# A change to a kernel

A Trainium2 kernel in raw Bass. Each change is traced through the code before it is run; then its result is given, and at the end why.

## The inputs

From the reference program:

~~~python
D_MODEL = 1024
BATCH = 1
SEQ = 1024
DEPTH = 1
N_MEM = 256
MLA_HEADS = 8
MLA_NOPE = 64
MLA_ROPE = 32
MLA_V = 64
MLA_Q_RANK = 256
MLA_KV_RANK = 128
MLA_WIDTH = MLA_HEADS * MLA_V
RET_HEADS = 4
RET_DK = 128
RET_DV = 128
RET_CHUNK = 128
RET_WIDTH = RET_HEADS * RET_DV
X_HEADS = 4
X_HEAD_DIM = D_MODEL // X_HEADS
D_FF = 2816
CONV_W = 3
Q_BLOCK = 128
ROPE_THETA = 10000.0
EPS = 1e-6
IN_WIDTH = MLA_Q_RANK + MLA_KV_RANK + MLA_ROPE + 2 * RET_HEADS * RET_DK + 2 * RET_WIDTH + 2 * D_MODEL
kernel_name = "hybrid_mla_retention_gated_block"
_drawn_inputs = setup_inputs
def setup_inputs(seed: int = 0) -> dict:
    key = jax.random.key(seed)
    ks = jax.random.split(key, 32)
    f32 = jnp.float32
    L = DEPTH
    def w(k, shape, fan_in):
        return jax.random.normal(k, shape, f32) * (fan_in ** -0.5)
    def gain(k, shape):
        return 1.0 + 0.05 * jax.random.normal(k, shape, f32)
    x = jax.random.normal(ks[0], (BATCH, SEQ, D_MODEL), f32)
    mem = jax.random.normal(ks[1], (BATCH, N_MEM, D_MODEL), f32)
    positions = jnp.broadcast_to(jnp.arange(SEQ, dtype=jnp.int32)[None, :], (BATCH, SEQ))
    return {
        "x": x,
        "mem": mem,
        "positions": positions,
        "g_mix": gain(ks[2], (L, D_MODEL)),
        "w_in": w(ks[3], (L, D_MODEL, IN_WIDTH), D_MODEL),
        "b_gate": 0.01 * jax.random.normal(ks[4], (L, 2 * D_MODEL), f32),
        "g_q_lat": gain(ks[5], (L, MLA_Q_RANK)),
        "w_uq": w(ks[6], (L, MLA_Q_RANK, MLA_HEADS * (MLA_NOPE + MLA_ROPE)), MLA_Q_RANK),
        "g_kv_lat": gain(ks[7], (L, MLA_KV_RANK)),
        "w_ukv": w(ks[8], (L, MLA_KV_RANK, MLA_HEADS * (MLA_NOPE + MLA_V)), MLA_KV_RANK),
        "w_proj_mla": w(ks[9], (L, MLA_WIDTH, D_MODEL), MLA_WIDTH),
        "g_ret": gain(ks[10], (L, RET_WIDTH)),
        "w_proj_ret": w(ks[11], (L, RET_WIDTH, D_MODEL), RET_WIDTH),
        "w_out": w(ks[12], (L, D_MODEL, D_MODEL), D_MODEL),
        "g_cross": gain(ks[13], (L, D_MODEL)),
        "g_mem": gain(ks[14], (L, D_MODEL)),
        "w_xq": w(ks[15], (L, D_MODEL, D_MODEL), D_MODEL),
        "w_xkv": w(ks[16], (L, D_MODEL, 2 * D_MODEL), D_MODEL),
        "w_xo": w(ks[17], (L, D_MODEL, D_MODEL), D_MODEL),
        "g_ffn": gain(ks[18], (L, D_MODEL)),
        "w_up": w(ks[19], (L, D_MODEL, 2 * D_FF), D_MODEL),
        "w_conv": w(ks[20], (L, CONV_W, 2 * D_FF), CONV_W),
        "b_conv": 0.01 * jax.random.normal(ks[21], (L, 2 * D_FF), f32),
        "w_down": w(ks[22], (L, D_FF, D_MODEL), D_FF),
        "g_final": gain(ks[23], (D_MODEL,)),
    }
def setup_inputs(seed=0):
    import zlib
    import numpy as np
    out = dict(_drawn_inputs(seed))
    spreads = {}
    factors = {'b_gate': 8.0,
     'g_q_lat': 8.0,
     'g_kv_lat': 8.0,
     'g_ret': 3.153,
     'g_cross': 8.0,
     'g_mem': 6.977,
     'b_conv': 51.949,
     'g_ffn': 8.0}
    for name, (base, spread) in spreads.items():
        noise = np.random.default_rng([zlib.crc32(name.encode()), seed]).standard_normal(out[name].shape)
        drawn = base * np.exp(spread * noise) if base else spread * noise
        out[name] = __import__('jax').numpy.asarray(drawn.astype(out[name].dtype))
    for name, factor in factors.items():
        out[name] = (out[name] * factor).astype(out[name].dtype)
    return out
~~~

## The kernel

This version passes the check below. Parts that the changes do not touch are left out, as marked.

~~~python
import numpy as np
import concourse.bass as bass
from concourse import mybir
from contextlib import ExitStack
D = 1024
T = 1024
P = 128
H2 = 512
KB = D // P
NT = T // P
CH = H2 // P
NMEM = 256
MB = NMEM // P
RH = 4
RDK = 128
MH = 8
NOPE, ROPE, DV = 64, 32, 64
QK = NOPE + ROPE
QR, KVR = 256, 128
# ... lines 20 to 22 left out
FB = FF // P
# ... lines 24 to 27 left out
UNITS = [(h, i) for h in range(MH) for i in QORDER]
PIECE0 = [sum(i // CH + 1 for _, i in UNITS[:w]) for w in range(len(UNITS) + 1)]
BANK0 = [("aux", 0, n) for n in range(4)]
for _w in range(1, len(UNITS) + 1):
    if _w < len(UNITS) and _w % NT in AUX_AT and _w // NT + 1 < MH:
        BANK0.append(("aux", _w // NT + 1, AUX_AT[_w % NT]))
    if _w % CH == 0:
        BANK0.append(("sum", _w // CH - 1))
# ... lines 36 to 42 stand in the diff
C_RQ = C_KR + ROPE
C_RK, C_RV, C_RG = C_RQ + RH * RDK, C_RQ + 2 * RH * RDK, C_RQ + 3 * RH * RDK
C_GA = C_RQ + 4 * RH * RDK
C_GR = C_GA + D
def starts(sizes):
    at, n = {}, 0
    for name, size in sizes:
        at[name] = n
        n += size
    return at, n
SLAB0, FF_SLAB0 = starts((("xkv", 2 * KB), ("ret", 4 * RH), ("ga", KB), ("gr", 2 * KB), ("lat", 4), ("mla", 4), ("mix", KB // 2),
                          ("out", KB), ("xq", KB), ("xo", KB)))
NSLAB = FF_SLAB0 + sum(2 * g + KB for g in FGROUPS)
# ... lines 56 to 62 stand in the diff
VA11, VS2, VS1, VS3, VA12, VS4, VA22 = range(7)
NV = 7
# ... lines 65 to 84 left out
def build(nc, x, mem, pos, slabs, small, const, out):
    f32, f32r, i32 = mybir.dt.float32, mybir.dt.float32r, mybir.dt.int32
    ALU, ACT, AX = mybir.AluOpType, mybir.ActivationFunctionType, mybir.AxisListType
    ds = bass.ds
    ctx = ExitStack()
    def place(kb, specs):
        with ExitStack() as st:
            if kb:
                st.enter_context(nc.sbuf_tensor(f"below_{specs[0][0]}", [P, int(kb * 256)], f32))
            return [st.enter_context(nc.sbuf_tensor(n, s, f32r if r else f32)) for n, s, r in specs]
    def at_least(eng, s, v):
        if not (isinstance(v, int) and v <= 0):
            eng.wait_ge(s, v)
# ... lines 98 to 100 left out
    with ctx:
# ... lines 102 to 122 left out
        amax, aneg, asum, ainv = (sb(n, [P, 2, CH]) for n in ("amax", "aneg", "asum", "ainv"))
        sb("line_up_tiles", [P, 80])
        ps = ctx.enter_context(nc.psum_tensor("ps", [P, 8, H2], f32))
        uh, ul = place(0, [("uh", [P, KB, T], 1), ("ul", [P, KB, T], 1)])
        xs, ang, kk, junk = place(64, [("xs", [P, NT, D], 0), ("ang", [P, NT, NF], 0), ("kk", [P, NT, NF], 0),
                                       ("junk", [P, D], 0)])
        yth, ytl = place(64, [("yth", [P, RH, T], 1), ("ytl", [P, RH, T], 1)])
# ... lines 130 to 138 left out
        cqh, cql, ckh, ckl, kbh, kbl, lz, lsq, lr, lrq, zkr, krow, kr1, kr2 = place(64, [
            ("cqh", [P, QB, T], 1), ("cql", [P, QB, T], 1), ("ckh", [P, T], 1), ("ckl", [P, T], 1),
            ("kbh", [P, 2, T], 1), ("kbl", [P, 2, T], 1),
            ("lz", [P, 3, T], 0), ("lsq", [P, T], 0), ("lr", [P, T], 0), ("lrq", [P, NT, 2], 0),
            ("zkr", [ROPE, T], 0), ("krow", [P, NT, QK], 0), ("kr1", [P, NT, ROPE], 0),
            ("kr2", [P, NT, ROPE], 0)])
        vrh, vrl, qrow, qr1, qr2 = place(0, [("vrh", [P, NT, MH * DV], 1), ("vrl", [P, NT, MH * DV], 1),
                                             ("qrow", [P, NT, MH * QK], 0), ("qr1", [P, MH, ROPE], 0),
                                             ("qr2", [P, MH, ROPE], 0)])
        mqh, mql, p0h = place(64, [("mqh", [P, 2, H2], 1), ("mql", [P, 2, H2], 1), ("p0h", [P, CH, H2], 1)])
        (p0l,) = place(56, [("p0l", [P, CH, H2], 1)])
# ... lines 150 to 157 stand in the diff
                                        ("g1h", [P, KB, H2], 1), ("g1l", [P, KB, H2], 1)])
        acc, rbc, sq, ach, acl = place(128, [("acc", [P, 2, H2], 0), ("rbc", [P, 2, H2], 0), ("sq", [P, 2, H2], 0),
# ... lines 160 to 162 left out
        (mrow,) = place(0, [("mrow", [P, MB, D], 0)])
# ... lines 164 to 193 left out
        ident = cn[:, CN0["ident"]:CN0["ident"] + P]
# ... lines 195 to 201 left out
        def blk(t, i, lo=0, hi=T):
# ... lines 203 to 207 left out
        def half(b):
            return slice(b * H2, (b + 1) * H2)
        s_ga = nc.dram_tensor("s_ga", (KB, P, T), f32, kind="Internal").ap()
        s_mr = nc.dram_tensor("s_mr", (KB, P, T), f32, kind="Internal").ap()
        s_h = nc.dram_tensor("s_h", (KB, P, T), f32, kind="Internal").ap()
# ... lines 213 to 218 stand in the diff
            return t[i] if isinstance(i, int) else t[ds(i, 1)].rearrange("a p n -> (a p) n")
        S = {}
        for name in ("ld0 ld1 w_hi w_kv_hi w_ready w_used par done0 done1 free0 free1 "
                     "x_ld0 x_ld1 x_ld2 x_ld3 x_ld4 x_ld6 x_sq x_std x_rs x_row xT_t xT_hi xT_lo "
                     "cst angs sins "
                     "rows_qk rot_t rot t_qk qk_hi qk_lo kr_hi kr_lo rows_v v_hi v_lo s_t s_m s_hi s_lo kv_t r_st gn_rc "
# ... lines 225 to 231 stand in the diff
                     "xa_s xa_m xa_n xa_e xa_r xa_p xa_t xa_h xa_l xa_o xo_h xo_l "
                     "v_ready p_done f_v f_a f_w f_s f_p x_b x_t ld_a22 o_y out_st0 out_st1").split():
            S[name] = sem(name)
        d_done, d_free = (S["done0"], S["done1"]), (S["free0"], S["free1"])
        block = ctx.enter_context(nc.Block())
        @block.sync
        def _(sp):
            def value_slab(s):
                c, i = divmod(s - KB, SLOTS)
# ... lines 241 to 244 left out
            for r in range(MB):
                sp.dma_start(mrow[:, r, :], mem[r * P:(r + 1) * P, :]).then_inc(S["mm_ld"], 16)
# ... lines 247 to 316 left out
            for g, G in enumerate(FGROUPS):
                last = g == len(FGROUPS) - 1
                for m in range(G if last else KB):
# ... lines 320 to 323 left out
                    at = UP_AT[g] + 2 * G
# ... lines 325 to 337 left out
        def _(pool):
# ... lines 339 to 396 left out
            def round_of(i, extra=None):
                first, last = isinstance(i, int) and i == 0, isinstance(i, int) and i == FB - 1
# ... lines 399 to 434 left out
        def _(pe):
            def mm3(o, lh, ll, rh, rl, start, stop, freed=0, extra=None):
                l = pe.matmul(o, lh, rh, start=start, stop=False)
                if freed:
                    l.then_inc(S["w_used"], freed)
                if extra:
                    extra()
                pe.matmul(o, lh, rl, start=False, stop=False)
                return pe.matmul(o, ll, rh, start=False, stop=stop)
            def wslot(j, k, n=P, at=0, width=None):
# ... lines 445 to 451 stand in the diff
                    at_least(pe, d_free[b], u)
# ... lines 453 to 459 stand in the diff
                        between[b]()
            def dense_late(j, s, u, nk, act, ready):
                pe.wait_ge(S["w_ready"], s + 1)
                for ks in (range(nk - 1), (nk - 1,)):
                    for b in range(2):
                        for k in ks:
                            if k == 0:
                                pe.wait_ge(d_free[b], u)
                            ready(k, b)
                            l = mm3(ps[:, b, :], *wslot(j, k), *act(k, b), k == 0, k == nk - 1, int(b == k == 0))
                        if nk - 1 in ks:
                            l.then_inc(d_done[b], 1)
            def of(h, l):
                return lambda k, b: (h[:, k, half(b)], l[:, k, half(b)])
            pe.wait_ge(S["par"], 48)
            pe.wait_ge(S["mm_n"], MB)
# ... lines 476 to 481 left out
            def key_block(m):
# ... lines 483 to 485 left out
                for k in range(KB):
                    if m == 0:
                        pe.wait_ge(S["mm_lo"], k + 1)
                    l = mm3(ps[:, b, 0:NMEM], *wslot(m % SLOTS, k), mth[:, k, :], mtl[:, k, :], k == 0, k == KB - 1,
                            freed=int(k == 0 and m > 0))
# ... lines 491 to 560 left out
            def outs(h, u):
# ... lines 562 to 565 left out
                for j in range(CH):
                    c = slice(j * P, (j + 1) * P)
                    mm3(ps[:, 6, c], sh[:, c], sl[:, c], vh[:, c], vl[:, c], True, False)
                    l = mm3(ps[:, 6, c], qth[:, c], qtl[:, c], rsh[:, c], rsl[:, c], False, True)
                l.then_inc(S["y_t"], 1)
            def back_y(h, u):
                w = 2 * h + u
                pe.wait_ge(S["yn_done"], w + 1)
                at_least(pe, S["yg_done"], w)
# ... lines 575 to 580 stand in the diff
                new = (lambda f, u: None) if last else (lambda f, u: f(h, u))
                return (
# ... lines 583 to 588 left out
            for j, pair in enumerate(between(0)):
                dense(j, SLAB0["ret"] + j, USE0["ret"] + j, KB, of(uh, ul), between=pair,
                      ready=(None if j else u_ready))
            with pe.Fori(1, RH) as h:
                for j, pair in enumerate(between(h)):
# ... lines 594 to 610 stand in the diff
            ones2 = cn[:, CN0["ones"]:CN0["ones"] + 2]
            pe.wait_ge(d_free[1], USE0["lat"] + 3)
# ... lines 613 to 625 left out
            for j in range(QB):
                pe.wait_ge(S["w_ready"], SLAB0["mla"] + j + 1)
            HW = MH // 2 * QK
            for t in range(NT):
                for b in range(2):
                    pe.wait_ge(d_free[b], USE0["qrow"] + t)
                    for k in range(QB):
                        l = mm3(ps[:, b, 0:HW], cqh[:, k, t * P:(t + 1) * P], cql[:, k, t * P:(t + 1) * P],
                                wh[:, k, b * HW:(b + 1) * HW], wl[:, k, b * HW:(b + 1) * HW], k == 0, k == QB - 1,
                                freed=int(t == b == k == 0))
# ... lines 636 to 669 left out
            def m_scores(w):
# ... lines 671 to 678 left out
                for c in range(i // CH + 1):
                    n = min(CH, i + 1 - c * CH) * P
                    bank = 2 + 2 * (w % 2) + c
# ... lines 682 to 688 left out
            def m_turn(w):
                i = UNITS[w][1]
                pe.wait_ge(S["m_exp"], w + 1)
                for n in range(i // CH + 1):
# ... lines 693 to 697 left out
                    l.then_inc(S["m_ptt"], 1)
            def m_pv(g):
                h, b = divmod(g, 2)
                pe.wait_ge(S["m_ptl"], PIECE0[CH * (g + 1)])
# ... lines 702 to 704 left out
                else:
                    pe.wait_ge(S["aux_lo"], USE_OF["sum", g - 1] + 1)
# ... lines 707 to 715 left out
                for c in range(1, CH * (b + 1)):
# ... lines 717 to 728 stand in the diff
            m_scores(0)
            m_scores(1)
# ... lines 731 to 736 stand in the diff
                    m_scores(w + 2)
# ... lines 738 to 759 stand in the diff
                dense(j, SLAB0["out"] + j, USE0["out"] + j, KB, of(mih, mil))
            with pe.Fori(1, KB // 4) as i:
                for j in range(4):
                    dense(j, SLAB0["out"] + 4 * i + j, USE0["out"] + 4 * i + j, KB, of(mih, mil))
# ... lines 764 to 776 left out
            def first_dense(n, s, u, act_):
                def ready(k, b):
# ... lines 779 to 786 left out
            def query_half(m, b):
# ... lines 788 to 791 left out
                for k in range(KB):
                    l = mm3(ps[:, b, :], *wslot(m % SLOTS, k), gh[:, k, :], gl[:, k, :], k == 0, k == KB - 1,
                            freed=int(b == k == 0))
# ... lines 795 to 824 left out
            def cross_half(b, ks):
# ... lines 826 to 829 left out
                for k in ks:
                    pe.wait_ge(S["xo_l"], 2 * (k // 2 * 2 + b) + k % 2 + 1)
                    l = mm3(ps[:, b, :], *wslot(0, k), xqh[:, k, half(b)], xql[:, k, half(b)], k == 0, k == KB - 1,
                            freed=int(b == k == 0))
# ... lines 834 to 972 left out
        def _(act):
            def copy(o, i, **kw):
                return act.activation(o, i, ACT.Copy, **kw)
# ... lines 976 to 1109 left out
            with act.Fori(1, RH) as h:
                order(h, lambda j, b: evac(h, j, b))
            def gate_a(m, b, p):
                act.wait_ge(d_done[b], USE0["ga"] + m + 1)
                if b == 0 and m >= 2:
                    act.wait_ge(S[f"g_st{p}"], 16 * (m // 2))
                act.activation(sig[:, p, half(b)], ps[:, b, :], ACT.Sigmoid,
                               bias=smc("b_gate", m)).then_inc(d_free[b], 1)
                if b == 1:
# ... lines 1119 to 1128 stand in the diff
                for p in range(2):
                    m = 2 * i + p
                    for b in range(2):
                        act.wait_ge(d_done[b], USE0["gr"] + 2 * m + 1)
                        if not first:
                            act.wait_ge(d_free[b], USE0["gr"] + 2 * m - 2)
# ... lines 1135 to 1140 stand in the diff
            gate_r(0, True)
            with act.Fori(1, KB // 2) as i:
# ... lines 1143 to 1145 left out
            for j in range(4):
                for b in range(2):
                    act.wait_ge(d_done[b], USE0["lat"] + j + 1)
# ... lines 1149 to 1157 left out
            act.activation(lrq[:, :, :], ps[:, 2, 0:2 * NT].rearrange("p (t c) -> p t c", c=2), ACT.Sqrt,
                           scale=1.0 / QR, bias=cnc("eps")).then_inc(S["l_std"], 1)
# ... lines 1160 to 1166 stand in the diff
                    act.wait_ge(d_done[b], USE0["qrow"] + t + 1)
                    copy(qrow[:, t, b * HW:(b + 1) * HW], ps[:, b, 0:HW], scale=lrq[:, t, 0:1]).then_inc(
# ... lines 1169 to 1173 left out
            R = slice(NOPE, QK)
# ... lines 1175 to 1178 left out
            for t in range(NT):
                act.wait_ge(d_done[t % 2], USE0["vrow"] + t // 2 + 1)
                copy(vrh[:, t, :], ps[:, t % 2, :]).then_inc(S["v_evh"], 1)
            def aux_hi(h, n):
                act.wait_ge(S["aux_t"], USE_OF["aux", h, n] + 1)
                b = n % 2
                if n < 2:
                    copy(kbh[0:NOPE, h % 2, half(b)], ps[0:NOPE, 0, :]).then_inc(S["aux_hi"], 1)
                else:
                    copy(mqh[0:QK, b, :], ps[0:QK, 0, :]).then_inc(S["aux_hi"], 1)
            def m_sum(g):
                h, b = divmod(g, 2)
                r = slice(h % 2 * DV, (h % 2 + 1) * DV)
                act.wait_ge(S["aux_t"], USE_OF["sum", g] + 1)
                copy(oT[r, h // 2, half(b)], ps[r, 0, :]).then_inc(S["aux_hi"], 1)
            def o_hi(fb, b):
                act.wait_ge(S["aux_lo"], USE_OF["sum", 4 * fb + 2 + b] + 1)
                copy(oth[:, fb, half(b)], oT[:, fb, half(b)]).then_inc(S["o_hi"], 1)
            def s2(w):
                c = 2 + 2 * (w % 2)
                return ps[:, c:c + 2, :].rearrange("p a n -> p (a n)")
# ... lines 1200 to 1209 stand in the diff
                for n in range(i // CH + 1):
                    q = PIECE0[w] + n
                    c0, c1 = CH * n, min(CH * (n + 1), i + 1)
                    act.wait_ge(S["m_ptt"], q + 1)
                    copy((p1h if g % 2 else p0h)[:, c0:c1, i % CH * P:(i % CH + 1) * P],
                         ps[:, 6 + q % 2, 0:(c1 - c0) * P].rearrange("p (a n) -> p a n", n=P)).then_inc(
                        S["m_pth"], 1)
            for n in range(4):
                aux_hi(0, n)
            NW = len(UNITS)
            m_exp(0)
            for w in range(NW):
                h, r = divmod(w, NT)
                if w > CH and w % CH == 1:
                    m_sum(w // CH - 1)
                m_pth(w)
                if w + 1 < NW:
                    m_exp(w + 1)
                if r in AUX_AT and h + 1 < MH:
# ... lines 1229 to 1258 stand in the diff
            def square(n, m, b, u, h_, sq_, gh=None, gname=None):
                act.wait_ge(d_free[b], u + m + 1)
# ... lines 1261 to 1264 left out
                if gh is not None and b == 0:
                    copy(blk(gh, m, 0, H2), blk(h_, m, 0, H2), scale=smc(gname, m)).then_inc(S["o_gh"], 1)
# ... lines 1267 to 1269 left out
            def rms(n):
                act.wait_ge(S["ss_t"], n + 1)
                act.activation(rsm[:, :, :], ps[:, 2, 0:2 * NT].rearrange("p (t c) -> p t c", c=2), ACT.Sqrt,
                               scale=1.0 / D, bias=cnc("eps")).then_inc(S["ss_s"], 1)
# ... lines 1274 to 1302 left out
            def xa_exp(v):
                act.wait_ge(S["xa_n"], v + 1)
                at_least(act, S["xa_t"], v - 1)
                for t in range(CH):
                    c = (t % 2) * NMEM
                    l = act.activation(pr[:, v % 2, t, :], ps[:, 2 + t // 2, c:c + NMEM], ACT.Exp, scale=XD ** -0.5,
                                       bias=aneg[:, v % 2, t:t + 1], accum_out=asum[:, v % 2, t:t + 1])
# ... lines 1310 to 1347 left out
            def v_hi(n, v):
                src, sem_, at = {VA11: (raw[:, 0, half(0)], "ld0", LD0), VA12: (raw[:, 0, half(1)], "ld0", LD0),
# ... lines 1350 to 1363 left out
            def scaled(k):
# ... lines 1365 to 1368 left out
                copy(hF[:, k + CH, H2:T] if k < 3 else bb3[:, :], hF[:, k + CH, H2:T],
                     scale=smc("g_ffn", k + CH)).then_inc(S["x_b"], 1)
# ... lines 1371 to 1533 left out
        def _(dve):
            def lo(o, full, h_):
                return dve.tensor_tensor(o, full, h_.bitcast(f32), ALU.subtract)
# ... lines 1537 to 1579 left out
            def x_rows(b):
                c = slice(CH * b, CH * (b + 1))
                dve.wait_ge(S["x_std"], b + 2)
                dve.reciprocal(rst_x[:, c], rst_x[:, c]).then_inc(S["x_rs"], 1)
                dve.wait_ge(S["x_rs"], b + 2)
                for t in range(CH * b, CH * (b + 1)):
                    dve.tensor_scalar(xs[:, t, :], xs[:, t, :], rst_x[:, t:t + 1], None, ALU.mult).then_inc(
                        S["x_row"], 1)
# ... lines 1588 to 1728 left out
            def mul_r(i, first):
                for p in range(2):
                    m = 2 * i + p
                    for b in range(2):
                        dve.wait_ge(d_done[b], USE0["gr"] + 2 * m + 2)
# ... lines 1734 to 1744 left out
            for n in range(2 * QB):
                j, b = divmod(n, 2)
                dve.wait_ge(S["l_e"], n + 1)
                stt(cql[:, j, half(b)], ps[:, b, :], smc("g_q_lat", j), cqh[:, j, half(b)].bitcast(f32), ALU.mult,
# ... lines 1749 to 1757 stand in the diff
            dve.wait_ge(S["k_row"], 1)
            co, si = cosT[:, :, R64:NF], sinT[:, :, R64:NF]
# ... lines 1760 to 1768 left out
            dve.tensor_tensor(krow[:, :, NOPE + R16:QK], k1[:, :, 1, :], k2[:, :, 1, :], ALU.add).then_inc(
                S["k_r2"], 2)
            for t in range(NT):
# ... lines 1772 to 1778 left out
                dve.tensor_tensor(qr1[:, :, 0:R16], x1, co, ALU.mult).then_inc(S["q_r1"], 1)
                dve.tensor_tensor(qr1[:, :, R16:ROPE], x2, co, ALU.mult).then_inc(S["q_r1"], 1)
                dve.tensor_tensor(qr2[:, :, 0:R16], x2, si, ALU.mult).then_inc(S["q_r1"], 1)
                dve.tensor_tensor(qr2[:, :, R16:ROPE], x1, si, ALU.mult).then_inc(S["q_r1"], 1)
                dve.wait_ge(S["q_r1"], 4 * t + 4)
                dve.tensor_tensor(x1, qr1[:, :, 0:R16], qr2[:, :, 0:R16], ALU.subtract)
                dve.tensor_tensor(x2, qr1[:, :, R16:ROPE], qr2[:, :, R16:ROPE], ALU.add).then_inc(S["q_rope"], 1)
                if t == 2:
                    for b in range(2):
                        dve.wait_ge(S["l_hi"], b + 1)
                        lo(ckl[:, half(b)], lz[:, QB, half(b)], ckh[:, half(b)]).then_inc(S["l_lo"], 1)
            R = slice(NOPE, QK)
            for b in range(2):
                dve.wait_ge(S["k_hi"], 2 * b + 2)
                for p in range(2):
                    lo(kbl[R, p, half(b)], ps[R, 6 + b, :], kbh[R, p, half(b)]).then_inc(S["k_lo"], 1)
            for t in range(NT):
                dve.wait_ge(S["v_evh"], t + 1)
                lo(vrl[:, t, :], ps[:, t % 2, :], vrh[:, t, :]).then_inc(d_free[t % 2], 1)
            def aux_lo(h, n):
                dve.wait_ge(S["aux_hi"], USE_OF["aux", h, n] + 1)
                b = n % 2
                r = slice(0, NOPE) if n < 2 else slice(0, QK)
                if n < 2:
                    lo(kbl[r, h % 2, half(b)], ps[r, 0, :], kbh[r, h % 2, half(b)]).then_inc(S["aux_lo"], 1)
                else:
                    lo(mql[r, b, :], ps[r, 0, :], mqh[r, b, :]).then_inc(S["aux_lo"], 1)
            def o_lo(fb, b):
                dve.wait_ge(S["o_hi"], 2 * fb + b + 1)
                lo(otl[:, fb, half(b)], oT[:, fb, half(b)], oth[:, fb, half(b)]).then_inc(S["o_lo"], 1)
            def m_max(w):
# ... lines 1810 to 1821 stand in the diff
                    q = PIECE0[w] + n
                    c0, c1 = CH * n, min(CH * (n + 1), i + 1)
                    at = (slice(None), slice(c0, c1), slice(i % CH * P, (i % CH + 1) * P))
                    dve.wait_ge(S["m_pth"], q + 1)
# ... lines 1826 to 1835 stand in the diff
                o = oT[r, h // 2, half(b)]
                dve.wait_ge(S["m_pv"], g + 1)
                dve.wait_ge(S["aux_hi"], USE_OF["sum", g] + 1)
                dve.tensor_tensor(o, ps[r, 1, :], o, ALU.mult).then_inc(S["aux_lo"], 1)
            for n in range(4):
                aux_lo(0, n)
# ... lines 1842 to 1848 stand in the diff
                    m_out(w // CH - 1)
                m_ptl(w)
                if r in AUX_AT and h + 1 < MH:
# ... lines 1852 to 1877 stand in the diff
                    hb = blk(h_, m, b * H2, (b + 1) * H2)
                    dve.tensor_tensor(hb, ps[:, b, :], res(b), ALU.add).then_inc(d_free[b], 1)
# ... lines 1880 to 1886 left out
                    dve.tensor_tensor(acc_[:, b, :], acc_[:, b, :], sq_[:, b, :], ALU.add).then_inc(S["o_ac"], 1)
            def acc_lo(n, acc_, ach_, acl_):
                dve.wait_ge(S["ac_h"], n + 1)
                lo(acl_[:, :, :], acc_[:, :, :], ach_[:, :, :]).then_inc(S["ac_l"], 1)
            def rms_inv(n):
                dve.wait_ge(S["ss_s"], n + 1)
                dve.reciprocal(rsm[:, :, :], rsm[:, :, :]).then_inc(S["rb_r"], 1)
# ... lines 1894 to 1901 left out
            def h0_block(m):
# ... lines 1903 to 1908 stand in the diff
            acc_lo(0, acc, ach, acl)
            g1_lo(0, hT, g1h, g1l, "g_cross")
            rms_inv(0)
            dve.wait_ge(S["rb_c"], 1)
            def query_lo(m, b):
                dve.wait_ge(d_done[b], USE0["xq"] + m + 1)
                dve.tensor_tensor(xf[:, b, :], ps[:, b, :], rbc[:, b, :], ALU.mult).then_inc(d_free[b], 1)
                dve.wait_ge(S["xq_h"], 2 * m + b + 1)
                lo(xql[:, m, half(b)], xf[:, b, :], xqh[:, m, half(b)]).then_inc(S["xq_l"], 1)
            def xa_max(v):
                dve.wait_ge(S["xa_s"], v + 1)
                at_least(dve, S["xa_e"], v - 1)
                if v == 0:
                    dve.wait_ge(S["m_exp"], NW)
# ... lines 1923 to 1925 left out
                dve.tensor_scalar(aneg[:, v % 2, :], amax[:, v % 2, :], -XD ** -0.5, None, ALU.mult).then_inc(
# ... lines 1927 to 2007 left out
            def u_two(i, e):
                dve.wait_ge(S["p_done"], NV * i + VS2 + 1)
                dve.wait_ge(S["f_a"], a_at(i, "p1c"))
                first = isinstance(i, int) and i == 0
# ... lines 2012 to 2131 left out
    def cols(w, m, width=P):
# ... lines 2133 to 2197 left out
~~~

## The check

Each version is built for the chip and then run in the instruction-level simulator with its race detector on. The run must end, and the outputs must be finite and agree with the reference within bounds. A version can fail by a data race, a semaphore race, a deadlock, NaN or inf, wrong values, a read of memory that it has not written, or a refusal by the build. The simulator fills memory that was never written with NaN and refuses most reads of bytes that still belong to an earlier tile.

## Change 1, to the kernel above

~~~diff
--- before.py
+++ after.py
@@ -36,7 +36,6 @@
 USE_OF = {e: n for n, e in enumerate(BANK0)}
 SLOTS = 4
 RAWS = 2
-XR = 4
 PI = 3.1415925
 TWO_PI_PARTS = (6.25, 0.033203125, -1.7821788787841797e-05, -5.2954e-10)
 C_KV, C_KR = QR, QR + KVR
@@ -56,7 +55,7 @@
 assert NSLAB % SLOTS == 0 and all(v % SLOTS == 0 for v in SLAB0.values())
 DRAM_XKV = SLAB0["xo"] - 2 * KB
 USE0, FF_USE0 = starts((("xk", KB // 2), ("xv", 1), ("ret", 4 * RH), ("ga", KB), ("gr", 2 * KB), ("lat", 4), ("qrow", NT), ("vrow", NT // 2),
-                        ("xt", NT), ("mix", KB), ("out", KB), ("xq", KB), ("xo", KB)))
+                        ("mix", KB), ("out", KB), ("xq", KB), ("xo", KB)))
 FIN_USE0 = FF_USE0 + KB * len(FGROUPS)
 DN0 = FF_SLAB0
 UP_AT = [FF_SLAB0 + sum(2 * g + KB for g in FGROUPS[:n]) for n in range(len(FGROUPS))]
@@ -150,8 +149,10 @@
         oT, prow, p1h, p1l = place(104, [("oT", [P, RH, T], 0), ("prow", [P, 2, T], 0),
                                          ("p1h", [P, NT, H2], 1), ("p1l", [P, NT, H2], 1)])
         oth, otl = place(32, [("oth", [P, RH, T], 1), ("otl", [P, RH, T], 1)])
-        (xtile,) = place(64, [("xtile", [P, XR, D], 0)])
+        (xtile,) = place(120, [("xtile", [P, CH, D], 0)])
+        (xst,) = place(140, [("xst", [P, 4, 2, H2], 0)])
         (hT,) = place(0, [("hT", [P, KB, T], 0)])
+        sa0, mr0 = place(80, [("sa0", [P, 2, T], 0), ("mr0", [P, 2, T], 0)])
         mih, mil, sab, mrb = place(64, [("mih", [P, KB, T], 1), ("mil", [P, KB, T], 1), ("sab", [P, 2, T], 0),
                                         ("mrb", [P, 2, T], 0)])
         g0h, g0l, g1h, g1l = place(32, [("g0h", [P, KB, H2], 1), ("g0l", [P, KB, H2], 1),
@@ -213,6 +214,7 @@
         s_y = nc.dram_tensor("s_y", (KB, P, T), f32, kind="Internal").ap()
         s_f = nc.dram_tensor("s_f", (FB, P, T), f32, kind="Internal").ap()
         s_s = nc.dram_tensor("s_s", (FB, P, 2, T), f32, kind="Internal").ap()
+        s_x = nc.dram_tensor("s_x", (KB, P, T), f32, kind="Internal").ap()
         s_k = nc.dram_tensor("s_k", (2, P, KB, NMEM), f32, kind="Internal").ap()
         s_v = nc.dram_tensor("s_v", (2, P, MB, D), f32, kind="Internal").ap()
         def row(t, i):
@@ -225,7 +227,7 @@
                      "r_hi r_lo y_t gn_st var std yn_done yT_t yg_done y_hi y_lo "
                      "g_st0 g_st1 ld_k0 ld_k1 ld_k2 ld_k3 "
                      "l_e l_ss l_std l_rc l_c l_hi l_lo k_row k_r1 k_r2 k_T k_hi k_lo "
-                     "q_r1 q_rope v_evh o_hi o_lo aux_t aux_hi aux_lo m_s m_mx m_neg m_exp m_ptt m_pth m_ptl "
+                     "q_r1 q_rope v_evh o_hi o_lo aux_t aux_hi aux_lo m_s m_neg m_exp m_ptt m_pth m_ptl "
                      "m_pv m_ri sa_ld0 sa_ld1 mr_ld0 mr_ld1 mix_m mix_hi mix_lo "
                      "o_gh o_gl o_sq o_ac o_z ac_h ac_l ss_t ss_s rb_r rb_t rb_c g1_h g1_l h_sp "
                      "xq_h xq_l mm_ld mm_sq mm_n mm_t mm_hi mm_lo kv_h v_done mv_h mv_l kv_sp k_ld v_ld "
@@ -445,7 +447,7 @@
                 c = k * (width or n) + at
                 return wh[:, j, c:c + n], wl[:, j, c:c + n]
             def dense(j, s, u, nk, act, width=P, at=0, m=P, freed=1, first=True, between=(None, None),
-                      ready=None):
+                      ready=None, bank=0):
                 if first:
                     pe.wait_ge(S["w_ready"], s + 1)
                 for b in range(2):
@@ -453,7 +455,7 @@
                     for k in range(nk):
                         if ready:
                             ready(k, b)
-                        l = mm3(ps[0:m, b, :], *wslot(j, k, m, at, width), *act(k, b), k == 0, k == nk - 1,
+                        l = mm3(ps[0:m, bank + b, :], *wslot(j, k, m, at, width), *act(k, b), k == 0, k == nk - 1,
                                 freed if first and b == k == 0 else 0)
                     l.then_inc(d_done[b], 1)
                     if between[b]:
@@ -575,6 +577,18 @@
                 for j in range(CH):
                     l = pe.transpose(ps[:, 7, j * P:(j + 1) * P], yn[:, j * P:(j + 1) * P], ident)
                 l.then_inc(S["yT_t"], 1)
+            def x_turn(n):
+                b, k = divmod(n, KB)
+                if k == 0:
+                    for t in range(CH):
+                        pe.wait_ge(S[f"x_ld{t}"], 32 + 16 * b)
+                if n >= 4:
+                    pe.wait_ge(S["mm_hi"], KB + n - 3)
+                for t in range(CH):
+                    l = pe.transpose(ps[:, 2 + n % 4, t * P:(t + 1) * P], xtile[:, t, k * P:(k + 1) * P], ident)
+                l.then_inc(S["mm_t"], 1)
+            def x_turns(n):
+                return lambda: (x_turn(n), x_turn(n + 1))
             def between(h, last=False):
                 first = isinstance(h, int) and h == 0
                 old = (lambda f, u: None) if first else (lambda f, u: f(h - 1, u))
@@ -594,17 +608,23 @@
                     dense(j, SLAB0["ret"] + 4 * h + j, USE0["ret"] + 4 * h + j, KB, of(uh, ul), between=pair)
             for j, pair in enumerate(between(RH, last=True)):
                 dense(j, SLAB0["ga"] + j, USE0["ga"] + j, KB, of(uh, ul), between=pair)
-            with pe.Fori(1, KB // 4) as i:
-                for j in range(4):
-                    dense(j, SLAB0["ga"] + 4 * i + j, USE0["ga"] + 4 * i + j, KB, of(uh, ul))
+            for j in range(4):
+                x = 4 * (j - 2)
+                dense(j, SLAB0["ga"] + 4 + j, USE0["ga"] + 4 + j, KB, of(uh, ul),
+                      between=(x_turns(x), x_turns(x + 2)) if j >= 2 else (None, None))
             pe.wait_ge(S["y_lo"], 2 * RH)
-            with pe.Fori(0, KB // 2) as i:
+            def gates_and_heads(i, turns=None):
                 for j in range(4):
                     s, u = SLAB0["gr"] + 4 * i + j, USE0["gr"] + 4 * i + j
+                    x = KB + 4 * (j - 2)
+                    between = (x_turns(x), x_turns(x + 2)) if turns and j >= 2 else (None, None)
                     if j % 2 == 0:
-                        dense(j, s, u, KB, of(uh, ul))
+                        dense(j, s, u, KB, of(uh, ul), between=between)
                     else:
-                        dense(j, s, u, RH, of(yth, ytl))
+                        dense(j, s, u, RH, of(yth, ytl), between=between)
+            gates_and_heads(0, True)
+            with pe.Fori(1, KB // 2) as i:
+                gates_and_heads(i)
             for j in range(4):
                 dense(j, SLAB0["lat"] + j, USE0["lat"] + j, KB, of(uh, ul), m=(ROPE if j == 3 else P),
                       width=(ROPE if j == 3 else P))
@@ -717,12 +737,24 @@
                     for n in range(3):
                         one(c, n)
                 one(0, 2, stop=True).then_inc(S["m_pv"], 1)
-                pe.wait_ge(S["m_ri"], CH * (g + 1))
+                pe.wait_ge(S["m_ri"], g + 1)
                 pe.wait_ge(S["aux_lo"], USE_OF["sum", g])
                 for j in range(CH):
                     t = UNITS[CH * g + j][1] % CH
                     l = pe.transpose(ps[:, 0, t * P:(t + 1) * P], ainv[:, g % 2, j:j + 1].to_broadcast([P, P]), ident)
                 l.then_inc(S["aux_t"], 1)
+            def mix_first(b, ks):
+                if ks[0] == 0:
+                    if b == 0:
+                        pe.wait_ge(S["w_ready"], SLAB0["mix"] + 1)
+                    pe.wait_ge(S["m_exp"], NW - 1)
+                    pe.wait_ge(S["o_lo"], 2 * (RH - 1))
+                for k in ks:
+                    if k == RH - 1:
+                        pe.wait_ge(S["o_lo"], 2 * k + b + 1)
+                    l = mm3(ps[:, 2 + b, :], *wslot(0, k, P, 0, 2 * P), *of(oth, otl)(k, b), k == 0, k == RH - 1)
+                if ks[-1] == RH - 1:
+                    l.then_inc(d_done[b], 1)
             for n in range(4):
                 aux(0, n)
             NW = len(UNITS)
@@ -731,6 +763,11 @@
             for w in range(NW):
                 h, r = divmod(w, NT)
                 m_turn(w)
+                if w == NW - 2:
+                    mix_first(0, range(RH - 1))
+                if w == NW - 1:
+                    mix_first(1, range(RH - 1))
+                    mix_first(0, range(RH - 1, RH))
                 if r in AUX_AT and h + 1 < MH:
                     aux(h + 1, AUX_AT[r])
                 if w + 2 < NW:
@@ -738,22 +775,12 @@
                 if w and w % CH == 0:
                     m_pv(w // CH - 1)
             m_pv(2 * MH - 1)
-            for t in range(NT):
-                pe.wait_ge(S[f"x_ld{t % XR}"], 16 * (t // XR + 2))
-                for b in range(2):
-                    if t == 0:
-                        pe.wait_ge(S["aux_lo"], len(BANK0))
-                    else:
-                        pe.wait_ge(d_free[b], USE0["xt"] + t)
-                    for j in range(CH):
-                        k = CH * b + j
-                        l = pe.transpose(ps[:, b, j * P:(j + 1) * P], xtile[:, t % XR, k * P:(k + 1) * P], ident)
-                    l.then_inc(d_done[b], 1)
-            pe.wait_ge(S["o_lo"], 2 * RH)
+            mix_first(1, range(RH - 1, RH))
             for j in range(KB // 2):
                 for m in range(2):
-                    dense(j, SLAB0["mix"] + j, USE0["mix"] + 2 * j + m, RH, of(oth, otl), width=2 * P, at=m * P,
-                          first=(m == 0), freed=int(j > 0))
+                    if j or m:
+                        dense(j, SLAB0["mix"] + j, USE0["mix"] + 2 * j + m, RH, of(oth, otl), width=2 * P, at=m * P,
+                              first=(m == 0), freed=int(j > 0), bank=2 + 2 * (m % 2))
             dense_late(0, SLAB0["out"], USE0["out"], KB, of(mih, mil),
                        lambda k, b: pe.wait_ge(S["mix_lo"], 2 * k + b + 1))
             for j in range(1, 4):
@@ -1119,10 +1146,30 @@
                     for c in range(2):
                         act.wait_ge(d_free[c], USE0["ga"] + m + 1)
                     act.dma_start(row(s_ga, m), sig[:, p, :]).then_inc(S[f"g_st{p}"], 16)
+            def x_rows(b):
+                act.wait_ge(*((S["mm_t"], KB // 2 + KB) if b else (S["y_t"], 2 * RH)))
+                for t in range(CH):
+                    act.dma_start(xtile[:, t, :], x[(CH * b + t) * P:(CH * b + t + 1) * P, :]).then_inc(
+                        S[f"x_ld{t}"], 16)
+            def x_copy(n):
+                b, k = divmod(n, KB)
+                if k == 0:
+                    act.wait_ge(*((S["mm_ld"], 16 * MB + 64) if b else (S["y_t"], 2 * RH)))
+                q = n // 2 % 4
+                for e in range(2):
+                    act.wait_ge(S["mm_t"], KB // 2 + n + e + 1)
+                    copy(xst[:, q, e, :], ps[:, 2 + (n + e) % 4, :]).then_inc(S["mm_hi"], 1)
+                act.wait_ge(S["mm_hi"], KB + n + 2)
+                act.dma_start(s_x[k:k + 2, :, half(b)].rearrange("k p n -> p k n"), xst[:, q, :, :]).then_inc(
+                    S["mm_ld"], 16)
             order(RH, lambda j, b: gate_a(j, b, j % 2), last=True)
+            x_rows(0)
             for m in range(4, KB):
                 for b in range(2):
                     gate_a(m, b, m % 2)
+                    if m >= 6:
+                        x_copy(4 * (m - 6) + 2 * b)
+            x_rows(1)
             for p in range(2):
                 act.wait_ge(S[f"g_st{p}"], 16 * (KB // 2))
             def gate_r(i, first):
@@ -1135,6 +1182,11 @@
                         apart(act, i)
                         act.activation(sig[:, p, half(b)], ps[:, b, :], ACT.Sigmoid,
                                        bias=smc("b_gate", KB + m)).then_inc(d_free[b], 1)
+                        if first and p == 1:
+                            x_copy(KB + 2 * b)
+                    if first and p == 1:
+                        x_copy(KB + 4)
+                        x_copy(KB + 6)
                     for b in range(2):
                         act.wait_ge(d_free[b], USE0["gr"] + 2 * m + 2)
                     act.dma_start(row(s_mr, m), mxr[:, p, :]).then_inc(S[f"g_st{p}"], 16)
@@ -1160,7 +1212,7 @@
             act.wait_ge(S["l_ss"], 2)
             act.activation(lr[:, :], ps[:, 4:6, :].rearrange("p a n -> p (a n)"), ACT.Sqrt, scale=1.0 / KVR,
                            bias=cnc("eps")).then_inc(S["l_std"], 1)
-            act.wait_ge(S["l_rc"], 1)
+            act.wait_ge(S["l_rc"], 2)
             HW = MH // 2 * QK
             for t in range(NT):
                 for b in range(2):
@@ -1200,10 +1252,13 @@
             def m_exp(w):
                 n = (UNITS[w][1] + 1) * P
                 act.wait_ge(S["m_neg"], w + 1)
+                if w % CH == 0:
+                    at_least(act, S["m_ri"], w // CH - 1)
                 if w >= 2:
                     act.wait_ge(S["m_ptt"], PIECE0[w - 1])
-                act.activation(prow[:, w % 2, 0:n], s2(w)[:, 0:n], ACT.Exp, scale=QK ** -0.5,
-                               bias=aneg[:, 0, w % 4:w % 4 + 1], accum_out=asum[:, 0, w % 4:w % 4 + 1]).then_inc(S["m_exp"], 1)
+                act.activation(prow[:, w % 2, 0:n], s2(w)[:, 0:n], ACT.Exp,
+                               bias=aneg[:, 0, w % 4:w % 4 + 1],
+                               accum_out=asum[:, w // CH % 2, w % CH:w % CH + 1]).then_inc(S["m_exp"], 1)
             def m_pth(w):
                 i, g = UNITS[w][1], w // CH
                 at_least(act, S["m_pv"], g - 1)
@@ -1229,30 +1284,28 @@
                     aux_hi(h + 1, AUX_AT[r])
                 if h == MH - 1 and r < 4:
                     o_hi(r // 2, r % 2)
-                if h == MH - 1 and r >= 6:
-                    o_hi(2, r - 6)
-            for t in range(XR):
-                act.dma_start(xtile[:, t, :], x[t * P:(t + 1) * P, :]).then_inc(S[f"x_ld{t}"], 16)
+                if h == MH - 1 and 4 <= r < 6:
+                    o_hi(2, r - 4)
+            o_hi(3, 0)
+            act.wait_ge(S["m_s"], NW)
+            for m in range(2):
+                act.dma_start(sa0[:, m, :], s_ga[m]).then_inc(S[f"sa_ld{m}"], 16)
+                act.dma_start(mr0[:, m, :], s_mr[m]).then_inc(S[f"mr_ld{m}"], 16)
             m_sum(2 * MH - 1)
-            for b in range(2):
-                o_hi(3, b)
-            for t in range(NT):
-                for b in range(2):
-                    act.wait_ge(d_done[b], USE0["xt"] + t + 1)
-                    copy(hT[:, CH * b:CH * (b + 1), t * P:(t + 1) * P],
-                         ps[:, b, :].rearrange("p (a n) -> p a n", a=CH)).then_inc(d_free[b], 1)
-                if t + XR < NT:
-                    act.dma_start(xtile[:, t % XR, :], x[(t + XR) * P:(t + XR + 1) * P, :]).then_inc(
-                        S[f"x_ld{t % XR}"], 16)
-                if t == 0:
-                    for m in range(2):
-                        act.dma_start(sab[:, m, :], s_ga[m]).then_inc(S[f"sa_ld{m}"], 16)
-                        act.dma_start(mrb[:, m, :], s_mr[m]).then_inc(S[f"mr_ld{m}"], 16)
+            o_hi(3, 1)
+            for m in range(2):
+                act.wait_ge(S[f"sa_ld{m}"], 16)
+                act.wait_ge(S[f"mr_ld{m}"], 16)
+                act.dma_start(sab[:, m, :], s_ga[m + 2]).then_inc(S[f"sa_ld{m}"], 16)
+                act.dma_start(mrb[:, m, :], s_mr[m + 2]).then_inc(S[f"mr_ld{m}"], 16)
+            act.wait_ge(S["mm_ld"], 16 * MB + 128)
+            for m in range(KB):
+                act.dma_start(hT[:, m, :], s_x[m]).then_inc(S["x_ld0"], 16)
             for m in range(KB):
                 for b in range(2):
                     act.wait_ge(S["mix_m"], 2 * m + b + 1)
-                    copy(mih[:, m, half(b)], sab[:, m % 2, half(b)]).then_inc(S["mix_hi"], 1)
-                if m + 2 < KB:
+                    copy(mih[:, m, half(b)], (sab if m >= 2 else sa0)[:, m % 2, half(b)]).then_inc(S["mix_hi"], 1)
+                if 2 <= m and m + 2 < KB:
                     act.wait_ge(S["mix_lo"], 2 * m + 2)
                     act.dma_start(sab[:, m % 2, :], s_ga[m + 2]).then_inc(S[f"sa_ld{m % 2}"], 16)
                     act.dma_start(mrb[:, m % 2, :], s_mr[m + 2]).then_inc(S[f"mr_ld{m % 2}"], 16)
@@ -1749,9 +1802,11 @@
                     ALU.subtract).then_inc(d_free[b], 1)
             dve.wait_ge(S["l_std"], 1)
             dve.reciprocal(lrq[:, :, :], lrq[:, :, :]).then_inc(S["l_rc"], 1)
+            dve.wait_ge(S["l_rc"], 1)
+            dve.tensor_scalar(lrq[:, :, :], lrq[:, :, :], QK ** -0.5, None, ALU.mult).then_inc(S["l_rc"], 1)
             dve.wait_ge(S["l_std"], 2)
             dve.reciprocal(lr[:, :], lr[:, :]).then_inc(S["l_rc"], 1)
-            dve.wait_ge(S["l_rc"], 2)
+            dve.wait_ge(S["l_rc"], 3)
             for b in range(2):
                 z_ = lz[:, QB, half(b)]
                 stt(z_, z_, smc("g_kv_lat"), lr[:, half(b)], ALU.mult, ALU.mult).then_inc(S["l_c"], 1)
@@ -1810,12 +1865,9 @@
                 n = (UNITS[w][1] + 1) * P
                 c = 2 + 2 * (w % 2)
                 dve.wait_ge(S["m_s"], w + 1)
-                at_least(dve, S["m_exp"], w - 1)
-                dve.tensor_reduce(amax[:, 0, w % 4:w % 4 + 1], ps[:, c:c + 2, :].rearrange("p a n -> p (a n)")[:, 0:n], AX.X,
-                                  ALU.max).then_inc(S["m_mx"], 1)
-                dve.wait_ge(S["m_mx"], w + 1)
-                dve.tensor_scalar(aneg[:, 0, w % 4:w % 4 + 1], amax[:, 0, w % 4:w % 4 + 1], -QK ** -0.5, None, ALU.mult).then_inc(
-                    S["m_neg"], 1)
+                at_least(dve, S["m_exp"], w - 3)
+                dve.tensor_reduce(aneg[:, 0, w % 4:w % 4 + 1], ps[:, c:c + 2, :].rearrange("p a n -> p (a n)")[:, 0:n], AX.X,
+                                  ALU.max, negate=True).then_inc(S["m_neg"], 1)
             def m_ptl(w):
                 i, g = UNITS[w][1], w // CH
                 for n in range(i // CH + 1):
@@ -1826,10 +1878,9 @@
                     lo((p1l if g % 2 else p0l)[at],
                        ps[:, 6 + q % 2, 0:(c1 - c0) * P].rearrange("p (a n) -> p a n", n=P),
                        (p1h if g % 2 else p0h)[at]).then_inc(S["m_ptl"], 1)
-            def m_inv(w):
-                dve.wait_ge(S["m_exp"], w + 1)
-                dve.reciprocal(ainv[:, w // CH % 2, w % CH:w % CH + 1], asum[:, 0, w % CH:w % CH + 1]).then_inc(
-                    S["m_ri"], 1)
+            def m_inv(g):
+                dve.wait_ge(S["m_exp"], CH * (g + 1))
+                dve.reciprocal(ainv[:, g % 2, :], asum[:, g % 2, :]).then_inc(S["m_ri"], 1)
             def m_out(g):
                 h, b = divmod(g, 2)
                 r = slice(h % 2 * DV, (h % 2 + 1) * DV)
@@ -1842,7 +1893,6 @@
             NW = len(UNITS)
             m_max(0)
             m_max(1)
-            m_inv(0)
             for w in range(NW):
                 h, r = divmod(w, NT)
                 if w > CH and w % CH == 1:
@@ -1852,26 +1902,34 @@
                     aux_lo(h + 1, AUX_AT[r])
                 if w + 2 < NW:
                     m_max(w + 2)
-                if w + 1 < NW:
-                    m_inv(w + 1)
+                if w % CH == CH - 1:
+                    m_inv(w // CH)
                 if h == MH - 1 and r < 4:
                     o_lo(r // 2, r % 2)
-                if h == MH - 1 and r >= 6:
-                    o_lo(2, r - 6)
+                if h == MH - 1 and 4 <= r < 6:
+                    o_lo(2, r - 4)
+            o_lo(3, 0)
             m_out(2 * MH - 1)
-            for b in range(2):
-                o_lo(3, b)
-            for m in range(KB):
-                dve.wait_ge(S[f"sa_ld{m % 2}"], 16 * (m // 2 + 1))
-                dve.wait_ge(S[f"mr_ld{m % 2}"], 16 * (m // 2 + 1))
-                for b in range(2):
-                    a_ = sab[:, m % 2, half(b)]
-                    dve.wait_ge(d_done[b], USE0["mix"] + m + 1)
-                    dve.tensor_tensor(a_, ps[:, b, :], a_, ALU.mult).then_inc(d_free[b], 1)
-                    dve.wait_ge(d_free[b], USE0["mix"] + m + 1)
-                    dve.tensor_tensor(a_, a_, mrb[:, m % 2, half(b)], ALU.add).then_inc(S["mix_m"], 1)
-                    dve.wait_ge(S["mix_hi"], 2 * m + b + 1)
-                    lo(mil[:, m, half(b)], a_, mih[:, m, half(b)]).then_inc(S["mix_lo"], 1)
+            o_lo(3, 1)
+            def mix_of(m, b):
+                a_ = (sab if m >= 2 else sa0)[:, m % 2, half(b)]
+                dve.wait_ge(d_done[b], USE0["mix"] + m + 1)
+                dve.tensor_tensor(a_, ps[:, 2 + 2 * (m % 2) + b, :], a_, ALU.mult).then_inc(d_free[b], 1)
+                dve.wait_ge(d_free[b], USE0["mix"] + m + 1)
+                dve.tensor_tensor(a_, a_, (mrb if m >= 2 else mr0)[:, m % 2, half(b)], ALU.add).then_inc(S["mix_m"], 1)
+            def mix_lo(m, b):
+                dve.wait_ge(S["mix_hi"], 2 * m + b + 1)
+                lo(mil[:, m, half(b)], (sab if m >= 2 else sa0)[:, m % 2, half(b)], mih[:, m, half(b)]).then_inc(
+                    S["mix_lo"], 1)
+            for q in range(2 * KB):
+                m, b = divmod(q, 2)
+                if b == 0:
+                    dve.wait_ge(S[f"sa_ld{m % 2}"], 16 * (m // 2 + 1))
+                    dve.wait_ge(S[f"mr_ld{m % 2}"], 16 * (m // 2 + 1))
+                mix_of(m, b)
+                if q:
+                    mix_lo((q - 1) // 2, (q - 1) % 2)
+            mix_lo(KB - 1, 1)
             def resid(n, m, u, h_, res, acc_, sq_, gh=None, gl=None, gname=None):
                 for b in range(2):
                     dve.wait_ge(d_done[b], u)
@@ -1903,6 +1961,7 @@
                 resid(0, m, USE0["out"] + m + 1, hT, lambda b: blk(hT, m, b * H2, (b + 1) * H2), acc, sq, g0h, g0l,
                       "g_cross")
             clear(0, acc)
+            dve.wait_ge(S["x_ld0"], 48 + 16 * KB)
             h0_block(0)
             with dve.Fori(1, KB) as m:
                 h0_block(m)
~~~

### Trace

1. The hunks, in order.
   - `XR` goes; `USE0` loses `("xt", NT)`.
   - `xtile` moves to 120 KiB; new tiles are `xst` at 140 and `sa0`, `mr0` at 80; new DRAM `s_x`.
   - Semaphore `m_mx` goes.
   - `dense` gains `bank`.
   - PE: `x_turn` and `x_turns` transpose x into banks 2 to 5 during the "ga" and first "gr" passes (`mm_t`, `mm_hi`).
   - `m_pv` waits on a per-group `m_ri`; `mix_first` uses banks 2 and 3 near the end of attention; the "xt" transposes go; mix alternates banks 2/3 and 4/5.
   - ACT: `x_rows`, `x_copy`; `l_rc` count 2; `m_exp` loses its scale and uses two `asum` sets; `o_hi(2, ·)` moves from r = 6, 7 to r = 4, 5; `o_hi(3, 0)` moves before `m_sum(15)`; new loads of `sa0`, `mr0`, `sab`, `mrb`, `hT`.
   - DVE: `lrq` takes QK ** -0.5; the max reduces with `negate=True` straight into `aneg`; `m_inv` is per group; `o_lo(2, ·)` moves to r = 4, 5; the mix loop is skewed; one `x_ld0` wait is added.

2. Use counts. "xt" used d_done and d_free eight times per half and every such increment is removed with it. `mix_first` increments `d_done[b]` once for m = 0, and `dense` skips only j = m = 0, so mix keeps 8 uses per half. The counts agree.

3. x transposes. j = 2 gives turns 0 to 3, j = 3 gives 4 to 7, then 8 to 15 in `gates_and_heads(0, True)`. Bank 2 + n % 4 is reused at n = 4 after `mm_hi >= KB + 1`, the first copy. `x_copy(4 * (m - 6) + 2 * b)` covers n = 0, 2, 4, 6; the "gr" calls cover 8 to 14. Staging slot q = n // 2 % 4 repeats at n = 8 behind `mm_ld >= 16 * MB + 64`, which needs all four earlier stores. Closed. The bytes under `xtile` and `xst` in that phase belong partly to tiles in omitted lines, so nothing is concluded there.

4. Softmax. `aneg` slot w % 4 is rewritten after `m_exp >= w - 3`, which includes exp of w - 4. `asum` set w // 4 % 2 is reused at w = 8 after `m_ri >= 1`, the inverse of group 0. The scale is in `lrq` before `qrow` is scaled: ACT waits `l_rc >= 2`, the second increment. `m_ri` counts g + 1 once per group. These close.

5. Late banks. At w = 62, `m_turn(62)` has waited `m_exp >= 63`, so banks 2 and 3 are read out when `mix_first(0, ...)` starts; at w = 63 banks 4 and 5 are released by `m_exp >= 64`. The m = 1 dense also waits for `d_free` of m = 0. No bank conflict appears.

6. Layout of the tiles whose writes moved, in KiB per partition. `oth, otl = place(32, ...)` with [P, 4, 1024] fp32, 16 KiB each: `oth` 32 to 48, `otl` 48 to 64. Each fb takes 4 KiB, so `otl[:, 2, :]` is 56 to 60 and its half 0 is 56 to 58. `(p0l,) = place(56, [("p0l", [P, CH, H2], 1)])` is 8 KiB, 56 to 64; `p0l[:, 0, :]` is 56 to 58. The same bytes, therefore: is the last user of `p0l` finished when `o_lo(2, 0)` writes?

7. Users of `p0l`. `m_ptl` writes `(p1l if g % 2 else p0l)[at]` with g = w // 4, so even groups use it; the last is g = 14, w = 56 to 59. The reader is `m_pv(14)`, issued by PE under `if w and w % CH == 0: m_pv(w // CH - 1)`, thus at w = 60, after `m_turn(60)` and `m_scores(62)`. With b = 0 it covers blocks c = 0 to 3 and ends `one(0, 2, stop=True).then_inc(S["m_pv"], 1)`. Some matmul lines of `m_pv` are omitted, but the wait on `m_ptl` up to `PIECE0[60]` shows it consumes these lo pieces.

8. DVE at w = 60 (h = 7, r = 4), in order.
   - `m_out` needs w % 4 == 1, so it does not run.
   - `m_ptl(60)` waits `m_pth`; behind that ACT's `m_pth(60)` has `at_least(act, S["m_pv"], g - 1)` with g = 15: value 14, that is `m_pv(13)`. Its `m_ptt` comes from `m_turn(60)`, ahead of `m_pv(14)` in PE's order.
   - `m_max(62)` waits `m_s >= 63`; `m_scores(62)` is also ahead of `m_pv(14)`.
   - `m_inv` does not run, since 60 % 4 is 0.
   - Now `if h == MH - 1 and 4 <= r < 6: o_lo(2, r - 4)` gives `o_lo(2, 0)`, whose only wait is `o_hi >= 5`.

9. Does `o_hi` carry the missing order? ACT at w = 60 runs `m_pth(60)` and `m_exp(61)`, then `o_hi(2, 0)`, which waits `aux_lo >= USE_OF["sum", 10] + 1`: group 10. `m_exp(61)` waits `m_neg >= 62` and `m_ptt >= PIECE0[60]`, neither past `m_pv(14)`; its `m_ri` clause needs w % 4 == 0. `m_sum(14)` comes only at w = 61. No chain reaches the 15th `m_pv` increment.

10. The old placement was r = 6, 7, that is w = 62 and 63, after `m_out(14)` at w = 61 with `dve.wait_ge(S["m_pv"], g + 1)`, value 15. That wait ordered the write. In the new code `o_lo(2, 1)` at w = 61 still follows it; `o_lo(2, 0)` at w = 60 does not. The DVE write to 56–58 KiB and PE's read of `p0l` there are unordered. The Trainium skill states that the engines run in parallel and synchronize only through semaphores, with unsynced access to the same memory a real hazard.

11. The remaining tiles. `sa0`/`mr0` (80 to 96) lie over `kbh`, loaded after `m_s >= 64`; `mih` block 4 reuses 80 to 84 after ACT has waited `mix_lo >= 6` at m = 2, so `sa0` is consumed. `sab`/`mrb` (128 to 144) and `hT` (0 to 32) load after `m_sum(15)`, which follows the last P·V matmuls. `xst` reads in the stores finish before `hT` loads by `mm_ld >= 16 * MB + 128`. The DVE `x_ld0` wait of 48 + 128 matches three earlier increments plus eight.

12. Weighing: counts, banks and new tiles hold on the printed lines. The one fault is `o_lo(2, 0)` writing `otl` block 2 over `p0l` while `m_pv(14)` may still read it, with no semaphore path on any schedule. Wrong attention values may follow, but the race detector should meet the unordered pair first. The forecast is a data race in SBUF.

Verdict before the run: it fails with a data race (chance of passing: 4 in 100).

### Result

The version failed with a data race.

~~~text
RaceCondition: Single-core race (core 0)
WRITE(otl) without proper synchronization with prior op READ(p0l) which is PE instruction #4117, but this WRITE is only synchronized with PE instructions through #4115.
Prior Instruction I-4921 :  PE Matmult out=[dt.float32@ps_set+512:[[4096, 128], [1, 512]]] in=[dt.float32r@p0l_set:[[2048, 128], [1, 512]], dt.float32r@vrh_set+384:[[4096, 128], [1, 128]]] start_tensor_calc=False stop_tensor_calc=False tile_size=(128, 128) tile_position=(0, 0) 
Current Instruction I-12136 : DVE TensorTensor wait:S[o_hi]>=5 out=[dt.float32r@otl_set+2048:[[4096, 128], [1, 512]]] in=[dt.float32@oT_set+2048:[[4096, 128], [1, 512]], dt.float32@oth_set+2048:[[4096, 128], [1, 512]]] op=AluOpType.subtract  update:S[o_lo]++1
~~~

## Trying a fix

Step 10 found this fault: `otl_set+2048` is `o_lo(2, 0)` waiting `o_hi>=5`, and PE #4117 reads `p0l` in `m_pv(14)`. DVE is ordered only through #4115. Both block 2 low parts must follow `m_out(14)`, so they move to r = 5 and 6.

~~~diff
--- before.py
+++ after.py
@@ -1907,6 +1907,6 @@
                 if h == MH - 1 and r < 4:
                     o_lo(r // 2, r % 2)
-                if h == MH - 1 and 4 <= r < 6:
-                    o_lo(2, r - 4)
+                if h == MH - 1 and 5 <= r < 7:
+                    o_lo(2, r - 5)
             o_lo(3, 0)
             m_out(2 * MH - 1)
~~~

`m_out(14)` at w = 61 waits `m_pv >= 15`, so both writes follow the last read of `p0l`. The order and count of `o_lo` stay. `mix_first(0, ...)` waits for six after `m_turn(62)`, and everything DVE needs before `o_lo(2, 1)` at w = 62 is issued by then, so no cycle arises. The risk is a second fault in the late loads or the mix phase, which the stopped run may not have reached; the printed waits there appear closed. Chance of passing: 85 in 100.

The patched version passed the check.

The run confirms that the pair is now ordered and that no second fault stops the check; the patched version was not run on a chip. This cures the fault. Assigning #4117 to `m_pv(14)` rests partly on left-out matmul lines. `o_lo(2, 1)` at w = 61 already followed `m_out(14)`, so its shift was not needed: both could run at r = 5. The patch gives up one unit of the earlier placement for each write.

## Why change 1 failed

The rule is that a write over another tile's bytes must be ordered after the last access to those bytes. When that access is on another engine, a wait on the writing engine must cover it, directly or through waits on other engines. Before the change, `m_out(14)` at w = 61, through `dve.wait_ge(S["m_pv"], g + 1)`, stood ahead of both `o_lo(2, ·)` calls.

The Trainium skill calls unsynced access to the same memory a real hazard, so a chip could compute wrong attention sums (not run).

The trace in hindsight. The forecast was right. Steps 6 to 10 decided it, and they hold.

Step 11 says `sa0`/`mr0` "lie over `kbh`". With `QB` likely 2, from 256 ranks over 128 partitions, `ckh` and `ckl` fill 80 to 88 under `sa0`; just `mr0` (88 to 96) covers `kbh`. It also closes `xst` against `hT`, yet `xst` (140 to 156) lies under `p1h` and `p1l`, written before the `mm_ld` wait. Step 3 left open only the phase of the x transposes, so step 12's claim that the new tiles hold on the printed lines was not shown for `xst`. The patched version passed with those lines.

To carry over. When a write is moved earlier in a software pipeline, compute the bytes its tile shares with other placed tiles, and check that the write is still ordered after their last access, directly or through a chain of waits.
